# A change to a kernel

A Trainium2 kernel in raw Bass. Each change is traced through the code before it is run; then its result is given, and at the end why.

## The inputs

From the reference program:

~~~python
D_MODEL = 2048
BATCH = 1
SEQ = 256
DEPTH = 1
PLE_DIM = 256
MIX_WIDTH = D_MODEL // 2
CHUNK = 64
EPS = 1e-6
GLA_HEADS = 4
GLA_DK = MIX_WIDTH // 8
GLA_DV = MIX_WIDTH // GLA_HEADS
GLA_LORA = 16
GLA_GATE_NORMALIZER = 16.0
RWKV_HEAD = 64
RWKV_HEADS = MIX_WIDTH // RWKV_HEAD
RWKV_W_LORA = 64
RWKV_A_LORA = 64
RWKV_V_LORA = 32
RWKV_G_LORA = 160
RWKV_GN_EPS = 64e-5
RET_HEADS = 4
RET_DK = MIX_WIDTH // 8
RET_DV = MIX_WIDTH // RET_HEADS
ROPE_BASE = 10000.0
D_FF = 5504
CONV_W = 3
GLA_QK = GLA_HEADS * GLA_DK
GLA_SPLITS = (GLA_QK, 2 * GLA_QK, 2 * GLA_QK + MIX_WIDTH, 2 * GLA_QK + 2 * MIX_WIDTH)
GLA_COLS = 2 * GLA_QK + 2 * MIX_WIDTH + GLA_LORA
RWKV_SPLITS = (MIX_WIDTH, 2 * MIX_WIDTH, 3 * MIX_WIDTH, 3 * MIX_WIDTH + RWKV_W_LORA,
               3 * MIX_WIDTH + RWKV_W_LORA + RWKV_A_LORA)
RWKV_COLS = 3 * MIX_WIDTH + RWKV_W_LORA + RWKV_A_LORA + RWKV_G_LORA
RET_QK = RET_HEADS * RET_DK
RET_SPLITS = (RET_QK, 2 * RET_QK, 2 * RET_QK + MIX_WIDTH)
~~~

The reference program's inputs, by name, type and shape:

~~~text
x: float32 [1, 256, 2048]
p: float32 [1, 1, 256, 256]
positions: int32 [1, 256]
mix_norm: float32 [1, 2048]
w_in: float32 [1, 2048, 15664]
gla_w_decay: float32 [1, 16, 512]
gla_b_decay: float32 [1, 512]
gla_norm: float32 [1, 256]
rwkv_mu: float32 [1, 3360]
rwkv_w0: float32 [1, 1024]
rwkv_w2: float32 [1, 64, 1024]
rwkv_a0: float32 [1, 1024]
rwkv_a2: float32 [1, 64, 1024]
rwkv_g2: float32 [1, 160, 1024]
rwkv_k_k: float32 [1, 1024]
rwkv_k_a: float32 [1, 1024]
rwkv_r_k: float32 [1, 16, 64]
rwkv_ln_w: float32 [1, 1024]
rwkv_ln_b: float32 [1, 1024]
rwkv_v0: float32 [0, 1024]
rwkv_v1: float32 [0, 1024, 32]
rwkv_v2: float32 [0, 32, 1024]
w_br_gla: float32 [1, 1024, 2048]
w_br_rwkv: float32 [1, 1024, 2048]
w_br_ret: float32 [1, 1024, 2048]
w_o: float32 [1, 2048, 2048]
ffn_norm: float32 [1, 2048]
w_up: float32 [1, 2048, 11008]
conv_w: float32 [1, 3, 5504]
conv_b: float32 [1, 5504]
w_down: float32 [1, 5504, 2048]
ple_norm: float32 [1, 2048]
w_ple_gate: float32 [1, 2048, 2048]
w_ple_proj: float32 [1, 256, 2048]
final_norm: float32 [2048]
~~~

## The kernel

This version passes the check below. Parts that the changes do not touch are left out, as marked.

~~~python
import math
from contextlib import ExitStack
import numpy as np
import concourse.bass as bass
from concourse import mybir
F32 = mybir.dt.float32
F32R = mybir.dt.float32r
I32 = mybir.dt.int32
U8 = mybir.dt.uint8
ALU = mybir.AluOpType
ACT = mybir.ActivationFunctionType
P = 128
T = 256
# ... lines 14 to 29 left out
CL = 128
# ... lines 31 to 36 left out
COL = {}
# ... lines 38 to 41 left out
S_KR = S_MISC + 8
S_QKVG = S_KR + 32
S_V = S_QKVG + 96
S_GB = S_V + 16
S_RW = S_GB + 96
S_O = S_RW + 48
S_UP = S_O + 32
S_DOWN = S_UP + 172
S_PLE = S_DOWN + 88
N_CHUNK = S_PLE + 36
LEVELS = 7
IN_SQUARE = 4
STAGED = 8
def bass_hybrid_block(nc, stream, xT, prm, const, masks, dmask, pos, lora, pT, outT):
    FIX = 16512
    KB = 1024
    ctx = ExitStack()
    with ctx:
        def at(name, shape, off, dt=F32):
            return nc.alloc_sbuf_tensor_at(name, shape, dt, offset=off)
        def sem(name):
            return ctx.enter_context(nc.semaphore(name))
        o = FIX
        RAW = at("raw", [P, RING, CH], o); o += 16 * KB
        WH = at("w_hi", [P, RING, CH], o, F32R); o += 16 * KB
        WL = at("w_lo", [P, RING, CH], o, F32R); o += 16 * KB
        HH = at("h_hi", [P, DT, T], o, F32R); o += 16 * KB
        HL = at("h_lo", [P, DT, T], o, F32R); o += 16 * KB
# ... lines 70 to 76 stand in the diff
        U = o
        assert U + 119 * KB <= 229344, U
        def un(name, shape, kb, dt=F32):
            return at(name, shape, U + int(kb * KB), dt)
        EPSC, GNEPSC, RKC = ES[:, MT:MT + 1], ES[:, MT + 1:MT + 2], ES[:, MT + 2:MT + 3]
        IDENT, BLK, ONES, PERM = CST[:, 0, :], CST[:, 1, :], CST[:, 2, :], CST[:, 3, :]
        def prmc(name, k):
            return PRM[:, COL[name][0] + k:COL[name][0] + k + 1]
# ... lines 85 to 91 stand in the diff
        UBUF = un("shift_u", [P, 4, T + 1], 112)
        DBUF = un("shift_d", [P, 4, T], 107)
        LORA = un("lora", [P, 3, MW], 64)
        LG = un("log_a", [P, HEADS, T], 88)
        LT1 = un("log_t1", [P, HEADS, T], 80)
        LT2 = un("log_t2", [P, HEADS, T], 84)
        BR = un("branch", [P, 2, 24, T], 40)
        MD = un("mid_diff", [P, 4], 117)
        T1 = un("t1", [P, 4, T], 96)
        T2 = un("t2", [P, 4, T], 100)
        T3 = un("t3", [P, 4, T], 104)
        T4 = un("t4", [P, 4, T], 108)
        SG = un("sig", [P, 4, T], 112)
        ROW1 = un("one_row", [P, T], 118)
        COS = un("cos", [P, T], 76)
        SIN = un("sin", [P, T], 77)
        RT = un("rope_t", [P, 2, T], 94)
        PI32 = un("pos", [P, T], 104, I32)
        RA = un("angle", [P, T], 105)
        RB = un("angle_b", [P, T], 106)
        RC = un("angle_c", [P, T], 107)
        DM = un("dmask", [P, HEADS, 384], 96)
        SR = un("scores", [P, 2, 384], 102)
        RS4 = un("att_rs", [P, HEADS, T], 92)
        GI = un("gla_inc", [P, HEADS, T], 92)
        GD = un("gla_dec", [P, HEADS, T], 96)
        GSC = un("gla_sc", [P, 2, NC, CL], 100)
        GKT = un("gla_kt", [P, 2, CL], 102)
# ... lines 120 to 129 left out
        XT = un("x_t", [P, 4, CL], 64)
# ... lines 131 to 133 left out
        TM = un("t_inv", [P, 4, CL], 88)
        ZM = un("t_inv_t", [P, 4, CL], 90)
        P1S = un("p1", [P, 4, CL], 92)
# ... lines 137 to 163 left out
        PXH = at("p_hi", [P, 2, T], MSK_AT, F32R)
        PXL = at("p_lo", [P, 2, T], MSK_AT + 2 * KB, F32R)
        GP = un("ple_gate", [P, 4, T], 38)
        DP = [ctx.enter_context(nc.psum_tensor(f"dense{s}", [P, 4, T], F32)) for s in range(2)]
        BK = [ctx.enter_context(nc.psum_tensor(f"side{s}", [P, 512], F32)) for s in range(4)]
# ... lines 169 to 236 left out
        p1_read = sem("p1_read")
        delta_mm = sem("delta_mm")
        t_grown = sem("t_grown")
# ... lines 240 to 257 left out
        gn_root = sem("gn_root")
        orw = sem("orw")
        orw_lo = sem("orw_lo")
        mg_hi = sem("mg_hi")
        mg_lo = sem("mg_lo")
        x_again = sem("x_again")
        conv_done = sem("conv_done")
        gelu_done = sem("gelu_done")
        act_f = sem("act_f")
        act_hi = sem("act_hi")
        act_lo = sem("act_lo")
        p_loaded = sem("p_loaded")
        p_hi = sem("p_hi")
        p_lo = sem("p_lo")
        p_proj = sem("p_proj")
        ple_sig = sem("ple_sig")
        ple_used = sem("ple_used")
        out_ready = [sem(f"out_ready{g}") for g in range(4)]
        rs_last = sem("rs_last")
        out_stored = sem("out_stored")
        block = ctx.enter_context(nc.Block())
        def lin(value, step, i):
            return value if i is None else value + step * i
        def bcast(ap, n):
            return ap.unsqueeze(2).to_broadcast([ap.shape[0], ap.shape[1], n])
        def mask(k, n):
            return MSK[:, k, :].unsqueeze(1).to_broadcast([P, n, P])
        def half(x, lv, h):
# ... lines 286 to 291 stand in the diff
            return bank[:, u * 64:(u + 1) * 64].rearrange("p (g m) -> p g m", m=2 ** lv)
        def half_mask(k, lv, h):
            x = half(MSK[:, k, :], lv, h)
            return x.unsqueeze(1).to_broadcast([P, 4, x.shape[1], x.shape[2]])
        def panel_read(eng, p):
            eng.wait_ge(set_free[p % 2], p // 2 + 2)
        class Steps:
            def __init__(self, eng, s):
                self.eng, self.sem, self.n, self.i, self.per, self.at0 = eng, s, 0, None, 0, 0
            def link(self, ins):
                self.n += 1
                ins.then_inc(self.sem, 1)
                self.eng.wait_ge(self.sem, lin(self.n, self.per, self.i))
            def enter(self, i, per):
                self.i, self.per, self.at0 = i, per, self.n
            def leave(self, turns):
                assert self.n - self.at0 == self.per, (self.sem, self.n - self.at0)
                self.n, self.i = self.at0 + turns * self.per, None
        @block.sync
        def _(sp):
            def load(n, i=None):
                slot = n % RING
                if n >= RING:
                    sp.wait_ge(lo_ready, lin(n - RING + 1, RING, i))
                row = n if i is None else n + RING * i
                sp.dma_start(RAW[:, slot, :], stream[bass.ds(row, 1)].rearrange("a p c -> p (a c)"))\
                    .then_inc(raw_loaded[slot], 16)
            sp.dma_start(PRM[:, :], prm).then_inc(prm_loaded[0], 16)
# ... lines 320 to 325 left out
            for g in (0, 2, 1, 3):
                t = slice(4 * g, 4 * g + 4)
# ... lines 328 to 331 left out
        def _(pe):
            mm = nc.tensor.matmul
            def begin(p, step=0, i=None):
                pe.wait_ge(set_free[p % 2], lin(p // 2 + 1, step // 2, i))
            def split(out, whi, wlo, xhi, xlo, start, stop):
                mm(out, whi, xhi, start=start, stop=False, skip_group_check=True)
                mm(out, whi, xlo, start=False, stop=False, skip_group_check=True)
                return mm(out, wlo, xhi, start=False, stop=stop, skip_group_check=True)
            def rows(slot, col, tiles, s, xhi, xlo, first, last, between=None):
                for m in range(tiles):
                    if m == 1 and between is not None:
                        between()
                    w = slice(col + m * P, col + (m + 1) * P)
# ... lines 345 to 362 left out
            def chunk_v(n, step, i, kt, s):
                pe.wait_ge(lo_ready, lin(n + 1, step, i))
                slot = n % RING
                for r in range(2):
                    k = kt + r
                    w = slice(r * 512, (r + 1) * 512)
                    for t in range(2):
                        tok = slice(t * P, (t + 1) * P)
                        out = DP[s][:, 2 * t:2 * t + 2, :].rearrange("p a b -> p (a b)")
                        mm(out, HH[:, k, tok], WH[:, slot, w], start=(k == 0), stop=False, skip_group_check=True)
                        mm(out, HL[:, k, tok], WH[:, slot, w], start=False, stop=False, skip_group_check=True)
                        ins = mm(out, HH[:, k, tok], WL[:, slot, w], start=False, stop=(k == DT - 1),
                                 skip_group_check=True)
                ins.then_inc(chunk_done, 1)
            def norm_sum(k, g, sq):
                pe.wait_ge(sq_added, 4 * k + g + 1)
                ins = mm(BK[3][:, 0:T], ONES, sq[:, 4 * g, :], start=(g == 0), stop=(g == 3))
# ... lines 380 to 399 left out
            def lora_products(c):
# ... lines 401 to 405 left out
                for m in range(4 * c, 4 * c + 4):
# ... lines 407 to 410 left out
                    mm(BK[m % 4][:, 0:T], w, x, start=True, stop=True).then_inc(lora_mm, 1)
            def key_norms(b):
                pe.wait_ge(kk_sq, b + 1)
                for j in range(4):
                    ins = mm(BK[j // 2][:, (j % 2) * T:(j % 2 + 1) * T], BLK, T2[:, j, :], start=True, stop=True)
                ins.then_inc(kk_ssq, 1)
            def rope(m):
                if m >= 2:
                    pe.wait_ge(rope_read, m - 1)
                mm(BK[m % 2][:, :], PERM, BR[:, 0, 2 * m:2 * m + 2, :], start=True, stop=True).then_inc(rope_mm, 1)
            vt = [BR[:, b, 8:16, :].rearrange("p (t a) c -> p t (a c)", t=2) for b in range(2)]
            def ret_scores(hd):
# ... lines 423 to 425 left out
                mm(BK[hd % 2][:, 0:T], k[:, 0:P], q, start=True, stop=True, skip_group_check=True)
                mm(BK[hd % 2][:, T:T + P], k[:, P:T], q[:, P:T], start=False, stop=True,
                   skip_group_check=True).then_inc(sc_mm, 1)
            def ret_out(hd):
# ... lines 430 to 432 left out
                for b in range(2):
                    v = slice(hd * DV + b * P, hd * DV + (b + 1) * P)
                    o = BK[2 + hd % 2]
                    mm(o[:, b * T:(b + 1) * T], vt[0][:, 0, v], SR[:, hd % 2, 0:T], start=(b == 0), stop=False,
                       skip_group_check=True)
                    ins = mm(o[:, b * T + P:(b + 1) * T], vt[0][:, 1, v], SR[:, hd % 2, T:T + P], start=False,
                             stop=(b == 1), skip_group_check=True)
                ins.then_inc(ov_mm, 1)
            def head_norm_sum(b):
                pe.wait_ge(on_added, b + 1)
                for hd in range(HEADS):
                    ins = mm(BK[hd // 2][:, (hd % 2) * T:(hd % 2 + 1) * T], ONES, BR[:, b, 8 + hd, :],
                             start=(hd % 2 == 0), stop=True, skip_group_check=True)
                ins.then_inc(on_ssq, 1)
            def gla_scores(hd):
# ... lines 448 to 451 left out
                for c in range(NC):
                    t = slice(c * CL, (c + 1) * CL)
                    ins = mm(BK[0][:, t], k[:, t], q[:, t], start=(c == 0), stop=(c == 1), skip_group_check=True)
                ins.then_inc(sc_mm, 1)
                nc.tensor.transpose(BK[1][:, 0:P], k[:, 0:P], IDENT).then_inc(gkt_mm, 1)
            def gla_state(hd):
                pe.wait_ge(gkt_read, hd + 1)
                mm(BK[2][:, 0:DV], GKT[:, hd % 2, :], vt[1][:, 0, hd * DV:(hd + 1) * DV], start=True, stop=True)\
                    .then_inc(gs_mm, 1)
            def gla_out(hd):
# ... lines 462 to 464 left out
                for b in range(2):
                    v = slice(hd * DV + b * P, hd * DV + (b + 1) * P)
                    o = BK[3][:, b * T:(b + 1) * T]
                    mm(o[:, 0:P], vt[1][:, 0, v], GSC[:, hd % 2, 0, :], start=(b == 0), stop=False,
                       skip_group_check=True)
                    mm(o[:, P:T], vt[1][:, 1, v], GSC[:, hd % 2, 1, :], start=False, stop=False,
                       skip_group_check=True)
                    ins = mm(o[:, P:T], GS[:, hd % 2, b * P:(b + 1) * P], BR[:, 1, hd, P:T], start=False,
                             stop=(b == 1), skip_group_check=True)
# ... lines 474 to 535 left out
            for b in range(2):
# ... lines 537 to 540 left out
                base = S_GB + 48 * b
                with pe.Fori(0, 4) as i:
                    def rank(value, per=1):
                        return lin(per * 4 * b + value, per, i)
                    def grams(which):
                        x, done, banks = ((BP, bgram, (0, 1)), (KP, kgram, (2, 3)))[which]
                        pe.wait_ge(staged, rank(STAGED, STAGED))
                        pe.wait_ge((bonus_done, var_read)[which], rank(1))
                        for c in range(NC):
                            for e in range(2):
                                ins = mm(BK[banks[c]][:, e * 2 * CL:(e + 1) * 2 * CL],
                                         x[:, e, c * CL:(c + 1) * CL], AR[:, c, :, :], start=(e == 0),
                                         stop=(e == 1), skip_group_check=True)
                        ins.then_inc(done, 1)
                    def tokens():
                        pe.wait_ge(kgram_read, rank(1))
                        for c in range(NC):
                            nc.tensor.transpose(BK[2][:, c * P:(c + 1) * P], VS[:, c * CL:(c + 1) * CL], IDENT)
                        nc.tensor.transpose(BK[2][:, 2 * P:3 * P], BS[:, 0:CL], IDENT)
                        nc.tensor.transpose(BK[2][:, 3 * P:4 * P], KS[:, 0:CL], IDENT).then_inc(vt_mm, 1)
                    def zeroed_wait(s, count):
                        pe.reg_mov(count_reg, count)
                        pe.wait_ge(zeroed, 8)
                        pe.wait_ge(s, count_reg)
                    def grow_a(lv):
                        if lv == 1:
                            pe.wait_ge(t_start, rank(1))
                        else:
                            zeroed_wait(t_grown, rank(lv - 1, LEVELS - 1))
                        for u in range(4):
# ... lines 571 to 576 stand in the diff
                        ins.then_inc(p1_mm, 1)
                    def grow_b(lv):
                        if lv == 1:
                            pe.wait_ge(vt_read, rank(1))
# ... lines 581 to 592 stand in the diff
                        ins.then_inc(delta_mm, 1)
                    def vh(c, e):
                        return VP[:, c, 3 * e, :]
                    def rhs(c):
                        if c == 0:
                            pe.wait_ge(vt_read, rank(1))
                            pe.wait_ge(kgram_read, rank(1))
                        else:
                            pe.wait_ge(s_read, rank(1))
                            mm(BK[0][:, 0:P], AR[:, 1, 0, :], SB[:, :], start=True, stop=False,
                               skip_group_check=True)
                        for e in range(2):
                            ins = mm(BK[0][:, e * 64:(e + 1) * 64], LAK[:, 2 * c + e, :], vh(c, e),
                                     start=(c == 0 and e == 0), stop=(e == 1), skip_group_check=True)
                        ins.then_inc(rhs_mm, 1)
                    def solve(c):
                        pe.wait_ge(rhs_read, rank(c + 1, 2))
                        pe.wait_ge(t_grown, rank(LEVELS - 1, LEVELS - 1))
                        for e in range(2):
                            ins = mm(BK[1][:, e * 64:(e + 1) * 64], ZM[:, 2 * c + e, :], RH[:, e * 64:(e + 1) * 64],
                                     start=(e == 0), stop=(e == 1), skip_group_check=True)
                        ins.then_inc(u_mm, 1)
                    def state():
                        pe.wait_ge(u_read, rank(1, 2))
                        mm(BK[2][:, 0:P], BKT[:, 0, :], UP[:, 0, 0:4:3, :], start=True, stop=False)
                        mm(BK[2][:, 0:P], BKT[:, 1, :], VP[:, 0, 0:4:3, :], start=False, stop=True).then_inc(s_mm, 1)
                    def outputs(c):
                        pe.wait_ge(u_read, rank(c + 1, 2))
                        t = slice(c * CL, (c + 1) * CL)
                        if c == 1:
                            mm(BK[3][:, t], SB[:, :], AR[:, 1, 1, :], start=False, stop=False,
                               skip_group_check=True)
                        for e in range(2):
                            mm(BK[3][:, t], UP[:, c, 2 * e:2 * e + 2, :], GRB[:, 2 * c + e, :], start=(c == 0 and e == 0),
                               stop=False, skip_group_check=True)
                            ins = mm(BK[3][:, t], VP[:, c, 2 * e:2 * e + 2, :], GRK[:, 2 * c + e, :], start=False,
                                     stop=(e == 1), skip_group_check=True)
                        if c == 1:
                            ins.then_inc(y_mm, 1)
                    def means():
                        pe.wait_ge(y_read, rank(1))
                        pe.wait_ge(rk_staged, rank(3, 3))
                        mm(BK[0][:, 0:T], BLK, YS[:, :], start=True, stop=True)
                        mm(BK[1][:, 0:T], BLK, PR[:, :], start=True, stop=True).then_inc(mean_mm, 1)
                    def variances():
                        pe.wait_ge(var_sq, rank(1))
                        mm(BK[2][:, 0:T], BLK, SQS[:, :], start=True, stop=True).then_inc(var_mm, 1)
# ... lines 640 to 666 left out
                    for c in range(8):
                        chunk(base + c, 12, i, 2 * c, p % 2, h, DT - 1, hop=lambda r: hop(2 * c + r))
                    begin(p + 1, 2, i)
                    for c in range(4):
                        chunk(base + 8 + c, 12, i, 2 * c, (p + 1) % 2,
# ... lines 672 to 677 left out
            for q in range(4):
                begin(p)
                for c in range(8):
                    chunk(S_RW + 8 * q + c, 0, None, 2 * c, p % 2, h, DT - 1)
                    if q == 0:
                        if c >= 4:
                            pe.wait_ge(g_read, c - 3)
                        w = slice(c * P, (c + 1) * P)
                        mm(BK[c % 4][:, 0:T], G2[:, 0, w], MISC[:, 1, :], start=True, stop=False)
                        mm(BK[c % 4][:, 0:T], G2[:, 1, w], MISC[:, 2, :], start=False, stop=True).then_inc(g_mm, 1)
# ... lines 688 to 749 left out
        def _(act):
            a = nc.scalar.activation
            steps = Steps(act, act_step)
            def hi(n, step=0, i=None):
# ... lines 754 to 757 left out
                a(WH[:, slot, :], RAW[:, slot, :], ACT.Copy).then_inc(hi_ready, 1)
            def tick(n, step=0, i=None):
                if n + 3 < N_CHUNK:
                    hi(n + 3, step, i)
# ... lines 762 to 766 left out
            def h_hi(k, g, sq):
                act.wait_ge(h_ready, 4 * k + g + 1)
                a(HH[:, 4 * g:4 * g + 4, :], sq[:, 4 * g:4 * g + 4, :], ACT.Copy).then_inc(hh_ready, 1)
# ... lines 770 to 776 left out
            for c in range(8):
                tick(S_MISC + c)
# ... lines 779 to 787 left out
            for q in range(4):
                for c in range(8):
                    tick(S_KR + 8 * q + c)
# ... lines 791 to 825 left out
            def decays(b, part):
                t = slice(4 * b, 4 * b + 4)
# ... lines 828 to 835 left out
            def o_read(b, hd):
                act.wait_ge(ov_mm, 4 * b + hd + 1)
                bank = BK[3] if b else BK[2 + hd % 2]
                a(BR[:, b, hd:8:4, :], bank[:, :].rearrange("p (e t) -> p e t", e=2), ACT.Copy).then_inc(ov_read, 1)
# ... lines 840 to 847 left out
            def output_hi(b):
                act.wait_ge(o_final, b + 1)
                a(OP[b][:, 0, :, :], BR[:, b, 0:8, :], ACT.Copy).then_inc(op_hi, 1)
            def side(b, q, c):
# ... lines 852 to 873 left out
                else:
# ... lines 875 to 885 left out
                    elif q == 4 and c % 2 == 0:
                        hd = c // 2
                        act.wait_ge(gkt_mm, hd + 1)
                        a(GKT[:, hd % 2, :], BK[1][:, 0:P], ACT.Copy).then_inc(gkt_read, 1)
                        if hd:
                            o_read(1, hd - 1)
                    elif q == 4:
# ... lines 893 to 895 left out
                        a(GS[:, hd % 2, :], BK[2][:, 0:DV], ACT.Copy, scale=GES[:, hd:hd + 1]).then_inc(gs_read, 1)
# ... lines 897 to 903 left out
            for b in range(2):
                for q in range(6 + 2 * b):
                    s = p % 2
                    for c in range(8):
                        tick(S_QKVG + 48 * b + 8 * q + c)
                        side(b, q, c)
                    panel_end(S_QKVG + 48 * b + 8 * q + 7)
                    if q < 2:
                        a(BR[:, b, 4 * q:4 * q + 4, :], DP[s][:, :, :], ACT.Copy).then_inc(set_free[s], 1)
                    elif q < 4:
                        for t in range(2):
                            lo_t = 8 + 4 * t + 2 * (q - 2)
                            ins = a(BR[:, b, lo_t:lo_t + 2, :], DP[s][:, 2 * t:2 * t + 2, :], ACT.Copy)
                        ins.then_inc(set_free[s], 1)
                    elif q < 6:
                        if q == 4:
                            act.wait_ge(shift_out, 5)
                        else:
                            panel_read(act, p - 1)
                        a(SG[:, :, :], DP[s][:, :, :], ACT.Sigmoid).then_inc(g_sig, 1)
                    else:
                        act.wait_ge(shift_out, q)
                        a(UBUF[:, :, 1:T + 1], DP[s][:, :, :], ACT.Copy).then_inc(set_free[s], 1)
                    p += 1
            act.wait_ge(shift_out, 8)
            for b in range(2):
                base = S_GB + 48 * b
                with act.Fori(0, 4) as i:
                    def rank(value, per=1):
                        return lin(per * 4 * b + value, per, i)
                    for k in range(12):
                        tick(base + k, 12, i)
                        if k == 1:
                            act.wait_ge(vt_mm, rank(2))
                            a(VP[:, :, 0:4:3, :], BK[2][:, 0:2 * P].rearrange("p (c e q) -> p c e q", c=2, e=2),
                              ACT.Copy)
                            a(BKT[:, :, :].rearrange("p a b -> p (a b)"), BK[2][:, 2 * P:], ACT.Copy)\
                                .then_inc(vt_read, 1)
                        elif 2 <= k < 8:
                            act.wait_ge(p1_mm, rank(k - 1, LEVELS - 1))
# ... lines 944 to 949 stand in the diff
                            act.wait_ge(rhs_mm, rank(k - 7, 2))
                            a(RH[:, :], BK[0][:, 0:P], ACT.Copy).then_inc(rhs_read, 1)
                        if k in (8, 10):
                            c = (k - 8) // 2
                            act.wait_ge(u_mm, rank(c + 1, 2))
                            a(UP[:, c, 0:4:3, :], BK[1][:, 0:P].rearrange("p (e q) -> p e q", e=2), ACT.Copy)\
                                .then_inc(u_read, 1)
                        if k == 10:
                            act.wait_ge(y_mm, rank(2))
                            a(YS[:, :], BK[3][:, 0:T], ACT.Copy).then_inc(y_read, 1)
                        if k == 11:
                            act.wait_ge(centred, rank(1))
                            a(SQS[:, :], KRV[:, bass.ds(MT + 4 * b + i, 1), :].rearrange("p a b -> p (a b)"),
                              ACT.Square).then_inc(var_sq, 1)
                            act.wait_ge(var_mm, rank(1))
                            a(RWA[:, bass.ds(4 * b + i, 1), :].rearrange("p a b -> p (a b)"), BK[2][:, 0:T],
                              ACT.Copy).then_inc(var_read, 1)
                        if k == 7:
                            panel_end(base + 7, 12, i)
                            if b == 0:
                                a(MG[:, bass.ds(4 * i, 4), :], DP[p % 2][:, :, :], ACT.Sigmoid)\
                                    .then_inc(set_free[p % 2], 1)
                            else:
                                act.wait_ge(merged, lin(1, 1, i))
                                a(GT1[:, :, :], DP[p % 2][:, :, :], ACT.Sigmoid).then_inc(set_free[p % 2], 1)
                p += 8
            act.wait_ge(var_read, 9)
            a(RT8[:, :, :], RWA[:, :, :], ACT.Sqrt, scale=1.0 / 64, bias=GNEPSC).then_inc(gn_root, 1)
            act.wait_ge(merged, 5)
            for q in range(4):
                for c in range(8):
                    tick(S_RW + 8 * q + c)
                    if q == 0:
                        act.wait_ge(g_mm, c + 1)
                        a(GG[:, c, :], BK[c % 4][:, 0:T], ACT.Copy).then_inc(g_read, 1)
                    elif (q, c) == (1, 2):
                        act.wait_ge(orw, 1)
                        a(OPR[0][:, :, :], KRV[:, MT:2 * MT, :], ACT.Copy).then_inc(orw, 1)
# ... lines 988 to 990 left out
            for q in range(4):
                for c in range(4):
                    tick(S_RW + 32 + 4 * q + c)
                act.wait_ge(merged, 6 + q)
                a(HH[:, 4 * q:4 * q + 4, :], MG[:, 4 * q:4 * q + 4, :], ACT.Copy).then_inc(mg_hi, 1)
                p += 1
            for q in range(4):
                for c in range(8):
                    tick(S_O + 8 * q + c)
# ... lines 1000 to 1010 left out
            def act_high(w, i, pc):
# ... lines 1012 to 1014 left out
                a(AH[:, bass.ds(tile, tiles), :], AV[:, 0:tiles, :], ACT.Copy).then_inc(act_hi, 1)
            for c in range(8):
                tick(S_UP + c)
# ... lines 1018 to 1024 left out
            with act.Fori(0, 10) as i:
                for q in range(2):
                    for c in range(8):
                        tick(S_UP + 8 + 8 * q + c, 16, i)
# ... lines 1029 to 1033 left out
            for c in range(4):
                tick(S_UP + 168 + c)
# ... lines 1036 to 1040 left out
            for q in range(4):
                for c in range(22):
                    tick(S_DOWN + 22 * q + c)
# ... lines 1044 to 1047 left out
                    elif (q, c) == (0, 14):
                        act.wait_ge(p_loaded, 16)
                        a(PXH[:, :, :], PX[:, :, :], ACT.Copy).then_inc(p_hi, 1)
# ... lines 1051 to 1056 left out
            for q in range(4):
                tick(S_PLE + q)
# ... lines 1059 to 1064 left out
                a(PG[:, 4 * q:4 * q + 4, :], DP[p % 2][:, :, :], ACT.Copy).then_inc(set_free[p % 2], 1)
# ... lines 1066 to 1069 left out
            for q in range(4):
                for c in range(8):
                    tick(S_PLE + 4 + 8 * q + c)
# ... lines 1073 to 1085 left out
        def _(dve):
# ... lines 1087 to 1094 left out
            def tick(n, step=0, i=None):
                if n + 3 < N_CHUNK:
                    lo(n + 3, step, i)
            def h_lo(g, k, sq):
                dve.wait_ge(hh_ready, 4 * k + g + 1)
                t = slice(4 * g, 4 * g + 4)
# ... lines 1101 to 1110 left out
            def times_gain(x, out, gain, g):
                t = slice(4 * g, 4 * g + 4)
                at = COL[gain][0] + 4 * g
                v.tensor_tensor(out[:, t, :], x[:, t, :], bcast(PRM[:, at:at + 4], T), ALU.mult).then_inc(h_ready, 1)
            def norm_n(rs, n):
                return rs[:, :].unsqueeze(1).to_broadcast([P, n, T])
            def residual(p, q, gain):
                t = slice(4 * q, 4 * q + 4)
# ... lines 1119 to 1151 left out
            c2 = float(np.float32(two_pi - c1) - np.float32(two_pi - c1) % np.float32(2.0 ** -19))
# ... lines 1153 to 1173 left out
            for c in range(8):
                tick(S_MISC + c)
# ... lines 1176 to 1181 left out
            for q in range(4):
                for c in range(8):
                    tick(S_KR + 8 * q + c)
# ... lines 1185 to 1190 left out
            def prepare(b, step):
                t = slice(4 * b, 4 * b + 4)
                kx, rx, ax, bx = KRV[:, t, :], KRV[:, MT + 4 * b:MT + 4 * b + 4, :], RWA[:, t, :], RWB[:, t, :]
                def chan(name):
                    at = COL[name][0] + 4 * b
                    return bcast(PRM[:, at:at + 4], T)
# ... lines 1197 to 1202 left out
                elif step == 2:
                    dve.wait_ge(lora_read, 8 * b + 8)
                    for m in range(4):
                        for c in range(NC):
                            t = slice(c * CL, (c + 1) * CL)
# ... lines 1208 to 1262 left out
            def gla_mask(hd):
# ... lines 1264 to 1267 left out
                v.copy_predicated(GSC[:, hd % 2, :, :], mask(1, 2), BK[0][:, 0:T].rearrange("p (c t) -> p c t", c=2))\
# ... lines 1269 to 1342 left out
            for b in range(2):
                for q in range(6 + 2 * b):
                    s = p % 2
                    for c in range(8):
                        tick(S_QKVG + 48 * b + 8 * q + c)
# ... lines 1348 to 1360 left out
            for b in range(2):
                base = S_GB + 48 * b
                with dve.Fori(0, 4) as i:
                    steps.enter(i, IN_SQUARE)
                    def rank(value, per=1):
                        return lin(per * 4 * b + value, per, i)
                    def pair(x, k0):
                        return x[:, bass.ds(k0 + 4 * b + i, 1), :].rearrange("p a b -> p (a b)")
                    def masked_wait(s, count):
                        dve.reg_mov(count_reg, count)
                        dve.wait_ge(masks_set, 1)
                        dve.wait_ge(s, count_reg)
                    for k in range(12):
                        if k == 0:
                            masked_wait(bgram, rank(1))
                            for c in range(NC):
                                g = BK[c][:, :].rearrange("p (e x t) -> p e x t", e=2, x=2)
                                u = slice(2 * c, 2 * c + 2)
                                v.copy_predicated(XT[:, u, :], mask(0, 2), g[:, :, 0, :])
                                v.copy_predicated(ZM[:, u, :], mask(2, 2), g[:, :, 0, :])
                                ins = v.copy_predicated(GRB[:, u, :], mask(1, 2), g[:, :, 1, :])
                            ins.then_inc(bgram_read, 1)
                            dve.wait_ge(bgram_read, rank(1))
                            v.transpose(TM[:, :, :], ZM[:, :, :]).then_inc(t_start, 1)
                        if 2 <= k < 8:
                            lv = k - 1
                            if lv == LEVELS - 1:
                                dve.wait_ge(delta_mm, rank(lv, LEVELS - 1))
                                v.tensor_copy(ZM[0:64, :, 64:P], BK[3][0:64, 0:2 * P]
# ... lines 1390 to 1404 stand in the diff
                                w = slice(64 * e, 64 * e + 64)
                                ins = v.tensor_scalar(SB[w, w], BK[2][w, w], ES[w, bass.ds(4 * b + i, 1)], None,
                                                      ALU.mult)
                            ins.then_inc(s_read, 1)
                        tick(base + k, 12, i)
                        if k == 0:
                            masked_wait(kgram, rank(1))
                            for c in range(NC):
                                g = BK[2 + c][:, :].rearrange("p (e x t) -> p e x t", e=2, x=2)
                                u = slice(2 * c, 2 * c + 2)
                                v.copy_predicated(LAK[:, u, :], mask(0, 2), g[:, :, 0, :])
                                ins = v.copy_predicated(GRK[:, u, :], mask(1, 2), g[:, :, 1, :])
                            ins.then_inc(kgram_read, 1)
                        if k == 11:
                            dve.wait_ge(mean_mm, rank(2))
                            v.scalar_tensor_tensor(out=pair(KRV, MT), in0=BK[0][:, 0:T], scalar=-1.0 / 64,
                                                   in1=YS[:, :], op0=ALU.mult, op1=ALU.add).then_inc(centred, 1)
                            v.tensor_tensor(pair(KRV, 2 * MT), BK[1][:, 0:T], pair(KRV, 2 * MT), ALU.mult)\
                                .then_inc(bonus_done, 1)
                            s = (p + 1) % 2
                            dve.wait_ge(chunk_done, lin(base + 12, 12, i))
                            mg = MG[:, bass.ds(4 * i, 4), :]
                            if b == 0:
                                v.tensor_tensor(mg, DP[s][:, :, :], mg, ALU.mult).then_inc(set_free[s], 1)
                            else:
                                v.tensor_tensor(GT1[:, :, :], DP[s][:, :, :], GT1[:, :, :], ALU.mult)\
                                    .then_inc(set_free[s], 1)
                                dve.wait_ge(set_free[s], lin((p + 1) // 2 + 2, 1, i))
# ... lines 1433 to 1436 left out
            for q in range(4):
                for c in range(8):
                    tick(S_RW + 8 * q + c)
# ... lines 1440 to 1459 left out
            for q in range(4):
                t = slice(4 * q, 4 * q + 4)
                for c in range(4):
                    tick(S_RW + 32 + 4 * q + c)
# ... lines 1464 to 1471 left out
            for q in range(4):
                for c in range(8):
                    tick(S_O + 8 * q + c)
# ... lines 1475 to 1508 left out
            for c in range(8):
                tick(S_UP + c)
# ... lines 1511 to 1514 left out
            with dve.Fori(0, 10) as i:
                steps.enter(i, 8)
                for q in range(2):
                    for c in range(8):
                        tick(S_UP + 8 + 8 * q + c, 16, i)
# ... lines 1520 to 1527 left out
            for c in range(4):
                tick(S_UP + 168 + c)
# ... lines 1530 to 1534 left out
            for q in range(4):
                for c in range(22):
                    tick(S_DOWN + 22 * q + c)
# ... lines 1538 to 1554 left out
            for q in range(4):
                tick(S_PLE + q)
# ... lines 1557 to 1562 left out
            def ple_add(q):
                t = slice(4 * q, 4 * q + 4)
# ... lines 1565 to 1567 left out
            def final_gain(g):
                dve.wait_ge(sq_ready, 12 + g + 1)
                t = slice(4 * g, 4 * g + 4)
                at = COL["fin"][0] + 4 * g
                link(v.tensor_tensor(XR[:, t, :], XR[:, t, :], bcast(PRM[:, at:at + 4], T), ALU.mult))
            for q in range(4):
                for c in range(8):
                    tick(S_PLE + 4 + 8 * q + c)
# ... lines 1576 to 1593 left out
            for g in (0, 2, 3):
                t = slice(4 * g, 4 * g + 4)
                v.tensor_tensor(XR[:, t, :], XR[:, t, :], norm_n(RS, 4), ALU.mult).then_inc(out_ready[g], 1)
        @block.gpsimd
        def _(pool):
            gp = nc.gpsimd
            pool.dma_start(CST[:, :, :], const).then_inc(prm_loaded[1], 16)
            pool.dma_start(MSKI[:, :, :], masks).then_inc(prm_loaded[2], 16)
# ... lines 1602 to 1616 left out
            gp.tensor_copy(MSK[:, :, :], MSKI[:, :, :]).then_inc(masks_set, 1)
# ... lines 1618 to 1624 left out
            for x, s in ((XT, zeroed), (LAK, zeroed), (GRB, zeroed), (GRK, zeroed),
                         (UP, zeroed), (VP, zeroed), (SB, zeroed), (P1S, zeroed), (BS, vt_mm), (AR, y_mm), (PR, mean_mm),
                         (YS, bonus_done), (SQS, var_read), (RH, merged)):
                gp.memset(x[tuple(slice(None) for _ in x.shape)], 0.0).then_inc(s, 1)
            pool.wait_ge(zeroed, 8)
            pool.wait_ge(rw_prep, 2)
            for b in range(2):
                pool.wait_ge(shift_out, 7 + b)
                with pool.Fori(0, 4) as i:
                    def rank(value, per=1):
                        return lin(per * 4 * b + value, per, i)
                    def pair(x, k0, rows=slice(None), cols=slice(None)):
# ... lines 1637 to 1650 left out
                    gp.tensor_copy(ZM[:, :, :], IDENT.unsqueeze(1).to_broadcast([P, 4, P])).then_inc(staged, 1)
# ... lines 1652 to 1673 left out
def _layout(inputs):
    f = lambda k: np.asarray(inputs[k])[0]
    def rows(w, cols):
        w = w[:, cols]
        kt = -(-w.shape[0] // (2 * P)) * 2
        full = np.zeros((kt * P, 512), np.float32)
        full[:w.shape[0], :w.shape[1]] = w
        return full.reshape(kt // 2, 2, P, 512).transpose(0, 2, 1, 3).reshape(kt // 2, P, CH)
    def sl(a, n):
        return slice(a, a + n)
    w = f("w_in")
    up, down, wo = f("w_up"), f("w_down"), f("w_o")
    parts = [rows(np.concatenate([w[:, sl(RWKV0 + 3 * MW, 288)], w[:, sl(RWKV0 - GLA_LORA, GLA_LORA)]], 1),
                  slice(None))]
    for base in (RWKV0 + MW, RWKV0):
        parts += [rows(w, sl(base + 512 * j, 512)) for j in range(2)]
    for base in (RET0, GLA0):
        parts += [rows(w, sl(base + 512 * j, 512)) for j in range(6)]
# ... lines 1692 to 1698 left out
    for j in range(21):
        parts.append(rows(np.concatenate([up[:, sl(256 * j, 256)], up[:, sl(DFF + 256 * j, 256)]], 1), slice(None)))
    last = np.concatenate([up[:, sl(256 * 21, P)], up[:, sl(DFF + 256 * 21, P)]], 1)
    parts.append(last.reshape(4, 4, P, 256).transpose(0, 2, 1, 3).reshape(4, P, CH))
    parts += [rows(down, sl(512 * j, 512)) for j in range(4)]
    parts += [rows(f("w_ple_proj"), sl(512 * j, 512)) for j in range(4)]
    parts += [rows(f("w_ple_gate"), sl(512 * j, 512)) for j in range(4)]
    stream = np.concatenate(parts, 0)
    def col(x, n):
        x = np.asarray(x).reshape(-1)
        full = np.zeros(n * P, np.float32)
        full[:x.size] = x
        return full.reshape(n, P).T
    mu = f("rwkv_mu")
    mu = np.concatenate([mu[MW:2 * MW], mu[:MW], mu[2 * MW:]])
    invf = (np.float32(10000.0) ** (-np.arange(0, DK, 2, dtype=np.float32) / np.float32(DK))).astype(np.float32)
    cw = f("conv_w")
    cols = dict(mix=f("mix_norm"), ffn=f("ffn_norm"), ple=f("ple_norm"), fin=inputs["final_norm"], mu=mu,
                w0=f("rwkv_w0"), a0=f("rwkv_a0"), k_k=f("rwkv_k_k"), k_a=f("rwkv_k_a"), r_k=f("rwkv_r_k"),
                ln_w=f("rwkv_ln_w"), ln_b=f("rwkv_ln_b"), bdec=f("gla_b_decay"), gnorm=f("gla_norm"), cw0=cw[0],
                cw1=cw[1], cw2=cw[2], cb=f("conv_b"), invf=np.concatenate([invf, invf]), pad=np.zeros(1, np.float32))
    prm = np.concatenate([col(cols[n], k) for n, k in _COLS], 1)
    lora = np.zeros((P, 5, MW), np.float32)
    lora[0:64, 0] = f("rwkv_w2")
    lora[64:128, 1] = f("rwkv_a2")
    lora[32:48, 2, 0:512] = f("gla_w_decay")
    g2 = f("rwkv_g2")
    lora[:, 3] = g2[0:P]
    lora[0:32, 4] = g2[P:]
    a, b = np.arange(P)[:, None], np.arange(P)[None, :]
    const = np.zeros((P, 4, P), np.float32)
    const[:, 0] = a == b
# ... lines 1731 to 1745 stand in the diff
    dmask = np.concatenate([dm, dm[:, :, 0:P]], 2).astype(np.float32)
    def chan(x, n):
        return np.asarray(x).T.reshape(n, P, T).transpose(1, 0, 2)
    return dict(stream=stream, xT=chan(inputs["x"][0], DT), prm=prm, const=const, masks=masks, dmask=dmask,
                pos=np.broadcast_to(np.asarray(inputs["positions"]).reshape(1, T), (P, T)), lora=lora,
                pT=chan(f("p")[0], 2))
def kernel(**inputs):
    import concourse.bacc as bacc
    from concourse.bass_utils import run_bass_kernel_spmd
    nc = bacc.Bacc("TRN2", target_bir_lowering=False, num_devices=1)
    arrays, args = {}, []
    for name, x in _layout(inputs).items():
        x = np.ascontiguousarray(x)
        arrays[f"in_{name}"] = x
        args.append(nc.dram_tensor(f"in_{name}", x.shape, mybir.dt.from_np(x.dtype), kind="ExternalInput").ap())
    out = nc.dram_tensor("out", (P, DT, T), F32, kind="ExternalOutput").ap()
    bass_hybrid_block(nc, *args, out)
    got = run_bass_kernel_spmd(nc, [arrays], core_ids=[0]).results[0]["out"]
    return np.ascontiguousarray(got.transpose(2, 1, 0).reshape(1, T, D))
~~~

## The check

Each version is built for the chip and then run in the instruction-level simulator with its race detector on. The run must end, and the outputs must be finite and agree with the reference within bounds. A version can fail by a data race, a semaphore race, a deadlock, NaN or inf, wrong values, a read of memory that it has not written, or a refusal by the build. The simulator fills memory that was never written with NaN and refuses most reads of bytes that still belong to an earlier tile.

## Change 1, to the kernel above

~~~diff
--- before.py
+++ after.py
@@ -70,7 +70,7 @@
         PRM = at("prm", [P, NPRM], o); o += (NPRM * 4 + 31) // 32 * 32
         CST = at("const", [P, 4, P], o); o += 2048
         MSK_AT = o
-        MSK = at("masks", [P, 10, P], o, U8); o += 10 * P
+        MSK = at("masks", [P, 7, P], o, U8); o += 7 * P
         MISC = at("misc", [P, 3, T], o); o += 3072
         ES = at("state_scale", [P, MT + 3], o); o += 64
         o = (o + 31) // 32 * 32
@@ -85,7 +85,7 @@
         RWA = un("rw_a", [P, MT, T], 0)
         RWB = un("rw_b", [P, MT, T], 8)
         KRV = un("rw_krv", [P, 3 * MT, T], 16)
-        MSKI = un("masks_int", [P, 10, P], 0, I32)
+        MSKI = un("masks_int", [P, 7, P], 0, I32)
         X0 = un("x_in", [P, DT, T], 88)
         SQ0 = un("sq_in", [P, DT, T], 64)
         RSTD = un("rstd_in", [P, T], 60)
@@ -286,6 +286,8 @@
             names = "u " if len(x.shape) == 3 else ""
             v = x.rearrange(f"p {names}(g h m) -> p {names}g h m", h=2, m=2 ** lv)
             return v[:, :, :, h, :] if names else v[:, :, h, :]
+        def sides(j):
+            return slice(64 * j, 64 * j + 32), slice(64 * j + 32, 64 * j + 64)
         def packed(bank, lv, u=None):
             if u is None:
                 return bank[:, 0:2 * P].rearrange("p (u g m) -> p u g m", u=4, m=2 ** lv)
@@ -571,6 +573,11 @@
                             if lv == LEVELS - 1:
                                 ins = mm(BK[1][64:P, u * 64:(u + 1) * 64], XT[0:64, u, 64:P], TM[0:64, u, 0:64],
                                          start=(u == 0), stop=(u == 3), skip_group_check=True)
+                            elif lv > IN_SQUARE:
+                                for j in range(2):
+                                    early, late = sides(j)
+                                    ins = mm(BK[1][late, 32 * u:32 * u + 32], XT[:, u, late], TM[:, u, early],
+                                             start=(u == 0), stop=(u == 3), skip_group_check=True)
                             else:
                                 ins = mm(packed(BK[1], lv, u), XT[:, u, :], half(TM[:, u, :], lv, 0), start=(u == 0),
                                          stop=(u == 3), skip_group_check=True)
@@ -581,12 +588,19 @@
                         zeroed_wait(p1_read, rank(lv, LEVELS - 1))
                         if lv == IN_SQUARE + 1:
                             for u in range(4):
-                                mm(packed(BK[2], lv, u), ZM[:, u, :], half(P1S[:, u, :], lv, 0), start=(u == 0),
-                                   stop=(u == 3), skip_group_check=True)
+                                for j in range(2):
+                                    early, late = sides(j)
+                                    mm(BK[2][late, 32 * u:32 * u + 32], ZM[:, u, late], P1S[:, u, early],
+                                       start=(u == 0), stop=(u == 3), skip_group_check=True)
                         for u in range(4):
                             if lv == LEVELS - 1:
                                 ins = mm(BK[3][0:64, u * 64:(u + 1) * 64], P1S[64:P, u, 0:64], ZM[64:P, u, 64:P],
                                          start=(u == 0), stop=(u == 3), skip_group_check=True)
+                            elif lv > IN_SQUARE:
+                                for j in range(2):
+                                    early, late = sides(j)
+                                    ins = mm(BK[3][early, 32 * u:32 * u + 32], P1S[:, u, early], ZM[:, u, late],
+                                             start=(u == 0), stop=(u == 3), skip_group_check=True)
                             else:
                                 ins = mm(packed(BK[3], lv, u), P1S[:, u, :], half(ZM[:, u, :], lv, 1), start=(u == 0),
                                          stop=(u == 3), skip_group_check=True)
@@ -944,6 +958,12 @@
                             if k == LEVELS:
                                 a(P1S[64:P, :, 0:64], BK[1][64:P, 0:2 * P].rearrange("p (u t) -> p u t", u=4),
                                   ACT.Copy).then_inc(p1_read, 1)
+                            elif k > IN_SQUARE + 1:
+                                for j in range(2):
+                                    early, late = sides(j)
+                                    ins = a(P1S[late, :, early],
+                                            BK[1][late, 0:P].rearrange("p (u t) -> p u t", u=4), ACT.Copy)
+                                ins.then_inc(p1_read, 1)
                             else:
                                 a(half(P1S[:, :, :], k - 1, 0), packed(BK[1], k - 1), ACT.Copy).then_inc(p1_read, 1)
                         elif k in (8, 9):
@@ -1390,15 +1410,22 @@
                                               .rearrange("p (u t) -> p u t", u=4)).then_inc(t_grown, 1)
                                 tick(base + k, 12, i)
                                 continue
+                            if lv > IN_SQUARE:
+                                dve.wait_ge(delta_mm, rank(lv, LEVELS - 1))
+                                for j in range(2):
+                                    early, late = sides(j)
+                                    v.tensor_copy(TM[late, :, early],
+                                                  BK[2][late, 0:P].rearrange("p (u t) -> p u t", u=4))
+                                    z = v.tensor_copy(ZM[early, :, late],
+                                                      BK[3][early, 0:P].rearrange("p (u t) -> p u t", u=4))
+                                z.then_inc(t_grown, 1)
+                                tick(base + k, 12, i)
+                                continue
                             masked_wait(delta_mm, rank(lv, LEVELS - 1))
-                            if lv == IN_SQUARE + 1:
-                                v.copy_predicated(half(TM[:, :, :], lv, 0), half_mask(9, lv, 0), packed(BK[2], lv))
                             z = v.copy_predicated(half(ZM[:, :, :], lv, 1), half_mask(2 + lv, lv, 1),
                                                   packed(BK[3], lv))
-                            if lv <= IN_SQUARE:
-                                link(z)
-                                z = v.transpose(TM[:, :, :], ZM[:, :, :])
-                            z.then_inc(t_grown, 1)
+                            link(z)
+                            v.transpose(TM[:, :, :], ZM[:, :, :]).then_inc(t_grown, 1)
                         if k == 9:
                             dve.wait_ge(s_mm, rank(1))
                             for e in range(2):
@@ -1731,15 +1758,13 @@
     const[:, 1] = a // 64 == b // 64
     const[:, 2] = 1.0
     const[:, 3] = np.where(a == (b + 64) % P, np.where(b < 64, -1.0, 1.0), 0.0)
-    masks = np.zeros((P, 10, P), np.int32)
+    masks = np.zeros((P, 7, P), np.int32)
     masks[:, 0] = a < b
     masks[:, 1] = a <= b
-    for lv in range(LEVELS):
+    for lv in range(IN_SQUARE + 1):
         m = 2 ** lv
         same = a // (2 * m) == b // (2 * m)
         masks[:, 2 + lv] = same & (a % (2 * m) < m) & (b % (2 * m) >= m)
-        if lv == IN_SQUARE + 1:
-            masks[:, 9] = masks[:, 2 + lv].T
     gamma = 1.0 - 2.0 ** (-5.0 - np.arange(HEADS))
     diff = np.arange(T)[None, :] - a
     dm = np.stack([np.where(diff >= 0, gm ** np.maximum(diff, 0), 0.0) * DK ** -0.5 for gm in gamma], 1)
~~~

### Trace

1. Hunks in order.
- `MSK` shrinks from `[P, 10, P]` to `[P, 7, P]` U8, so `MISC`, `ES` and `U` move down.
- `MSKI` shrinks to seven masks.
- `sides(j)` is new.
- `grow_a` at level 5 writes `BK[1]` as 32 by 32 blocks.
- `grow_b` at level 5 writes `BK[2]` and `BK[3]` likewise.
- ACT at k=6 copies only the late/early blocks into `P1S`.
- DVE at k=6 does plain copies into `TM` and `ZM`, then `tick` and `continue`. Levels 1 to 4 keep the link and the transpose.
- `_layout` builds seven masks.

2. Mask indices. The remaining predicated copies use `mask(0,2)`, `mask(1,2)`, `mask(2,2)` and `half_mask(2 + lv, lv, 1)` for lv 1 to 4, so the highest index is 6. `for lv in range(IN_SQUARE + 1)` fills 2 to 6. Every index that is used is filled.

3. `sides`: j=0 gives 0:32 and 32:64; j=1 gives 64:96 and 96:128. The outputs `BK[1][late, 32*u:32*u+32]` start at partitions 32 and 96 with M=32, N=32, K=128. The Trainium skill's TensorE page has column tiles begin at 0/32/64/96, so these starts are legal. The DVE and ACT copies also start at 0, 32, 64 or 96 with 32 partitions, with input and output in the same quadrant.

4. Does a start flag wipe a sibling block? At u=0, j=0 clears `BK[1]` quadrant 1 and j=1 clears quadrant 3. u=1 to 3 write new columns without start, where the bits are clear, so they overwrite. Each element is written once per level, and clearing bits leaves data in place. The same holds for `BK[2]` late and `BK[3]` early.

5. Level 5 mathematics. Before it, `ZM` is an identity plus masked entries inside 32-blocks, and `TM` is `v.transpose` of it, so both are block diagonal with 32-blocks.
- `XT[:, u, late]` against `TM[:, u, early]` gives the late rows of the product; the other rows of `TM` in those columns are zero.
- `P1S[:, u, early]` now has fresh values only in rows `late`; other rows hold level 4 products or the initial zeros of `gp.memset`. They meet `ZM[:, u, late]`, whose only nonzero rows are `late`. Stale finite numbers times zero add zero, so the suspicion of stale rows closes.

6. Is dropping the mask safe? Mask 7 had a%64<32 and b%64>=32 within one 64-block, which is every element of `ZM[early, :, late]`; mask 9 was its transpose, every element of `TM[late, :, early]`. Plain copies fill the same elements.
- Level 6 reads `TM[0:64, u, 0:64]`, `ZM[64:P, u, 64:P]` and `P1S[64:P, u, 0:64]`; the last is fully rewritten at k=7.

7. Counts at k=6, trip i=0, b=0: `p1_mm` is waited at 5, `p1_read` rises once on j=1's copy, `delta_mm` is waited at 5, `t_grown` rises once on the last DVE copy. At i=3, b=1 the waits are 24+5+18=47. One increment per level remains.
- The earlier copies of each group go through the same FIFO queue before the one that increments.
- Links per trip are four, at levels 1 to 4, matching `steps.enter(i, IN_SQUARE)`.
- The wait on `masks_set` dropped at level 5 goes with the masked copies. The new `continue` path calls `tick(base + k, 12, i)` first, and k=6 has no later branch to miss.

8. Bank sharing at level 5. PE writes `BK[2]` and `BK[3]` after `p1_read`; DVE reads them after `delta_mm`; PE returns to `BK[1]` only after `t_grown`. `BK[2]`'s earlier contents were taken by ACT before `vt_read`, waited on in `grow_b(1)`. No conflict is visible.

9. The shrunken region. Does anything else sit on `MSK_AT`? Two printed lines do: `PXH = at("p_hi", [P, 2, T], MSK_AT, F32R)` and `PXL = at("p_lo", [P, 2, T], MSK_AT + 2 * KB, F32R)`. Each is 2·256·4 = 2048 bytes, so together they cover MSK_AT+0 to +4096.
- Before: `MSK` 1280 plus `MISC` 3072 is 4352 bytes. `ES` began at +4352, 256 bytes beyond `PXL`.
- After: `MSK` 896 plus `MISC` 3072 is 3968 bytes. `ES` begins at +3968 and its 11 floats reach +4012; 64 bytes are reserved, so `o` is +4032. `MSK_AT` is 32-aligned, because `PRM` is rounded to 32 bytes and `CST` is 2048, so `U` is +4032.
- `PXL` therefore covers all of `ES` and the first 64 bytes of `U`.

10. What is hit? `EPSC` is `ES[:, MT:MT + 1]`, with MT=8 (MW=1024 over 128): byte +4000, float index (4000−2048)/4 = 488 of `PXL`, that is tile 1, token 232. After the low part of p is written, `EPSC` holds a residue of p in place of 1e-6.
- The `U` part is `PXL` tokens 240 to 255 of tile 1, lying on whatever buffer starts at offset 0 of the union at that time.

11. When? ACT writes `PXH` in the down phase, `elif (q, c) == (0, 14)` with `then_inc(p_hi, 1)`; the low half `PXL` goes with `p_lo`. The PLE projection that reads both comes at `S_PLE`, and the PLE norm and final norm come after the down phase.
- The root lines of those norms are left out. `EPSC` is a named epsilon column, its twin `GNEPSC` is a Sqrt bias at `gn_root`, and `rs_last` shows a final norm root. `EPSC` being the bias there is the natural reading, though not printed.
- `RKC` and the decay scales in `ES` are finished with by then.

12. Which failure is it? The later read of `EPSC` under `ES` takes bytes last written under `PXL`, a read of another tile's data. Order between the two is probable through the norm chain, so a race is not the obvious form.
- Numerically a residue of the split is small beside the mean square, so the epsilon alone might pass a loose bound.
- The buffer at `U+0` is left out. If it is live through down (activations or residual), the read takes foreign bytes too and values are plainly wrong; if it is written later, `PXL` may be lost before its matmul.

13. Weighing. The triangular solve change holds: blocks, flags, counts and masks all close. The fault is the overlay: seven mask rows no longer give `PXH` and `PXL` the 4096 bytes they need, and `PXL` runs 128 bytes over `ES` and the start of `U`. The forecast is that a read under `ES` or the first buffer of `U` meets `PXL`'s bytes; wrong values are the next likeliest form, and a pass remains only if those reads are dead or negligible.

Verdict before the run: it reads memory that it has not written, or goes out of bounds (chance of passing: 13 in 100).

### Result

The version read memory that it had not written, or went out of bounds.

~~~text
RuntimeError: Attempt to read data for sbuf tensor x_res_128 (id: 85) accessed memory that's potentially conflicting with
  - p_lo_140 (line 61, 
~~~

## Trying a fix

Step 9 found this overlay; step 10 gives the reach past `U`. The message puts `x_res_128` (id 85) on bytes of `p_lo_140` and is cut after "line 61,". `MSK` plus `MISC` must reserve 4096 bytes: `o += 8 * P` supplies them with seven masks kept.

~~~diff
--- before.py
+++ after.py
@@ -71,5 +71,5 @@
         CST = at("const", [P, 4, P], o); o += 2048
         MSK_AT = o
-        MSK = at("masks", [P, 7, P], o, U8); o += 7 * P
+        MSK = at("masks", [P, 7, P], o, U8); o += 8 * P
         MISC = at("misc", [P, 3, T], o); o += 3072
         ES = at("state_scale", [P, MT + 3], o); o += 64
~~~

`MISC` now begins at MSK_AT+1024 and ends at +4096, exactly where `PXL` ends, so `ES` and everything from `U` are clear of it. `U` becomes MSK_AT+4160, still 256 bytes below its place in the passing kernel, so the space assertion holds. No count or wait changes. The remaining risk is an overlay in a left-out line or a value fault at level 5 that the early stop hid; the trace of the solve makes the latter unlikely. Chance of passing: 91 in 100.

The patched version passed the check.

The run confirms that 4096 bytes below `ES` are enough for `p_lo` and that the level 5 solve, unchanged, agrees within the bounds; the patched version was not run on a chip. The patch cures the fault by moving storage and adds no order. It gives up 128 of the 384 bytes per partition that the change freed. The forecast's exact fit also means that nothing is spare: a smaller `MISC` would bring the overlap back.

## Why change 1 failed

The deciding rule is the checker's, given under the check: most reads may not take bytes that still belong to another tile. Before the change, ten mask rows and `MISC` left 256 spare bytes beyond the end of `PXL`, so the later overlay never reached `ES`. A chip would likely be harmed too: if `x_res` begins at `U`, sixteen floats per partition of it would hold low parts of p.

The trace in hindsight. Step 9 decided it, and its sums and step 10's positions hold. One detail of step 5 is false: the stale rows of `P1S[:, u, early]` do not hold only level 4 products or zeros. At level 4, `half(P1S[:, :, :], k - 1, 0)` covers only the first 16 of each 32 columns; the others keep products of lower levels, of an earlier trip's level 6, or zeros. All are finite and meet zeros, so the step's conclusion stands.

Step 12 put the read of `EPSC` first; the check stopped instead at a read of `x_res`, likely the buffer that the same step left open at `U+0`. Steps 11 and 12 rested on left-out lines: the norm roots, the `PXL` write and the tenant of `U`. The failing run does not settle whether the read of `EPSC` would have been refused as well. The patched version's pass, with the solve unchanged, supports steps 2 to 8 in the simulator only.

To carry over. When a change shrinks a tile whose address another buffer reuses, such as `MSK_AT` here, add up in bytes what the later overlay needs against everything allocated between that address and the next live tile.
